# A change to a kernel

A Trainium2 kernel in Tile. Each change is traced through the code before it is run; then its result is given, and at the end why.

## The inputs

From the reference program:

~~~python
D_MODEL = 1024
BATCH = 1
SEQ = 1024
DEPTH = 2
N_A = DEPTH // 2
N_B = DEPTH - N_A
N_VRES = max(N_A - 1, 0)
HEAD_DIM = 64
N_HEADS = D_MODEL // HEAD_DIM
D_FF = 4 * D_MODEL
DECAY_LORA = 64
AAA_LORA = 64
MV_LORA = 32
GATE_LORA = 160
Q_BLOCK = 128
N_MOD = 6
NORM_EPS = 1e-6
GN_EPS = 64e-5
L2_EPS = 1e-12
kernel_name = 'yoco_rwkv7_fox_hybrid'
_drawn_inputs = setup_inputs
def setup_inputs(seed: int = 0) -> dict:
    key = jax.random.key(seed)
    keys = iter(jax.random.split(key, 48))
    f32 = jnp.float32
    def nrm(shape, scale):
        return jax.random.normal(next(keys), shape, f32) * scale
    def unif(shape, lo, hi):
        return jax.random.uniform(next(keys), shape, f32, lo, hi)
    D = D_MODEL
    return {
        'x': nrm((BATCH, SEQ, D), 1.0),
        'c': nrm((BATCH, D), 1.0),
        'mod_w': nrm((DEPTH, D, N_MOD * D), 0.2 * D ** -0.5),
        'mod_b': nrm((DEPTH, N_MOD * D), 0.01),
        'norm_mix_g': 1.0 + nrm((DEPTH, D), 0.02),
        'norm_mlp_g': 1.0 + nrm((DEPTH, D), 0.02),
        'mlp_up': nrm((DEPTH, D, D_FF), D ** -0.5),
        'mlp_down': nrm((DEPTH, D_FF, D), D_FF ** -0.5),
        'rw_mu': unif((N_A, 6, D), 0.0, 1.0),
        'rw_wr': nrm((N_A, D, D), D ** -0.5),
        'rw_wk': nrm((N_A, D, D), D ** -0.5),
        'rw_wv': nrm((N_A, D, D), D ** -0.5),
        'rw_wo': nrm((N_A, D, D), D ** -0.5),
        'rw_w0': unif((N_A, D), -6.0, 0.0),
        'rw_w1': nrm((N_A, D, DECAY_LORA), D ** -0.5),
        'rw_w2': nrm((N_A, DECAY_LORA, D), 0.1 * DECAY_LORA ** -0.5),
        'rw_a0': nrm((N_A, D), 0.1),
        'rw_a1': nrm((N_A, D, AAA_LORA), D ** -0.5),
        'rw_a2': nrm((N_A, AAA_LORA, D), 0.1 * AAA_LORA ** -0.5),
        'rw_g1': nrm((N_A, D, GATE_LORA), D ** -0.5),
        'rw_g2': nrm((N_A, GATE_LORA, D), GATE_LORA ** -0.5),
        'rw_kk': 0.85 + nrm((N_A, D), 0.02),
        'rw_ka': 1.0 + nrm((N_A, D), 0.02),
        'rw_rk': nrm((N_A, N_HEADS, HEAD_DIM), 0.1),
        'rw_lnw': 1.0 + nrm((N_A, D), 0.02),
        'rw_lnb': nrm((N_A, D), 0.01),
        'rw_v0': 1.0 + nrm((N_VRES, D), 0.02),
        'rw_v1': nrm((N_VRES, D, MV_LORA), D ** -0.5),
        'rw_v2': nrm((N_VRES, MV_LORA, D), 0.1 * MV_LORA ** -0.5),
        'kv_norm_g': 1.0 + nrm((D,), 0.02),
        'kv_mod_w': nrm((D, 2 * D), 0.2 * D ** -0.5),
        'kv_mod_b': nrm((2 * D,), 0.01),
        'kv_w': nrm((D, 2 * D + N_HEADS), D ** -0.5),
        'kv_fb': unif((N_HEADS,), 1.0, 5.0),
        'kv_kg': 1.0 + nrm((HEAD_DIM,), 0.02),
        'fx_wqg': nrm((N_B, D, 2 * D), D ** -0.5),
        'fx_qg': 1.0 + nrm((N_B, HEAD_DIM), 0.02),
        'fx_wo': nrm((N_B, D, D), D ** -0.5),
        'final_g': 1.0 + nrm((D,), 0.02),
    }
def setup_inputs(seed=0):
    import zlib
    import numpy as np
    out = dict(_drawn_inputs(seed))
    spreads = {}
    factors = {'norm_mix_g': 2.76,
     'rw_w1': 8.0,
     'rw_w2': 8.0,
     'rw_kk': 4.916,
     'rw_ka': 4.842,
     'rw_lnw': 5.403,
     'rw_lnb': 24.213,
     'kv_norm_g': 8.0,
     'kv_mod_b': 8.0,
     'kv_kg': 8.0,
     'fx_qg': 8.0,
     'final_g': 23.912,
     'norm_mlp_g': 3.259}
    for name, (base, spread) in spreads.items():
        noise = np.random.default_rng([zlib.crc32(name.encode()), seed]).standard_normal(out[name].shape)
        drawn = base * np.exp(spread * noise) if base else spread * noise
        out[name] = __import__('jax').numpy.asarray(drawn.astype(out[name].dtype))
    for name, factor in factors.items():
        out[name] = (out[name] * factor).astype(out[name].dtype)
    return out
~~~

## The kernel

This version passes the check below. Parts that the changes do not touch are left out, as marked.

~~~python
from contextlib import ExitStack
import concourse.bass as bass
import concourse.tile as tile
from concourse import mybir
F32 = mybir.dt.float32
F32R = mybir.dt.float32r
BF16 = mybir.dt.bfloat16
AF = mybir.ActivationFunctionType
ALU = mybir.AluOpType
AX = mybir.AxisListType
PSUM = bass.MemoryType.PSUM
T = 1024
HT = 512
D = 1024
KT = 8
NH = 16
HD = 64
# ... lines 18 to 22 left out
_COLS = [("modb0", 48), ("modb1", 48), ("kvmodb", 16), ("nmix0", 8), ("nmix1", 8), ("nmlp0", 8), ("nmlp1", 8),
         ("mu", 48), ("a0", 8), ("kk", 8), ("ka", 8), ("rk", 8), ("lnw", 8), ("lnb", 8),
         ("kvg", 8), ("fing", 8), ("kg", 1), ("qg", 1), ("c", 8), ("fb", 1)]
PC = {}
_o = 0
for _n, _w in _COLS:
    PC[_n] = _o
    _o += _w
NPRM = _o
_CC = [("ident", 128), ("ones", 128), ("blk", 128), ("tri", 128), ("tri64", 128), ("mask", 128), ("m16", 64),
# ... lines 33 to 39 left out
def consts():
# ... lines 41 to 48 left out
    put("blk", (p // 64 == f // 64))
# ... lines 50 to 57 left out
class K:
# ... lines 59 to 61 left out
    def tap(self, name, src):
        if name in self.dbg:
            self.nc.sync.dma_start(out=self.dbg[name], in_=src)
    def col(self, name, i=0, n=1):
        o = PC[name] + i
        return self.prm[:, o:o + n]
    def cst(self, name, w=None):
        o = CC[name]
        return self.cs[:, o:o + (w or dict(_CC)[name])]
    def t(self):
        return self.tp.tile([128, HT], F32, name="t", tag="t")
    def bank(self):
        p, tag, n = self.banks[self.nbank % len(self.banks)]
        self.nbank += 1
        return p.tile([128, HT], F32, name=tag, tag=tag, bufs=n)
    def small(self):
        p, tag, n = self.smalls[self.nsmall % len(self.smalls)]
        self.nsmall += 1
        return p.tile([128, HT], F32, name=tag, tag=tag, bufs=n)
    def load_w(self, src, shape=(128, KT, 128)):
        nc = self.nc
        raw = self.wp.tile(list(shape), F32, name="wraw", tag="wraw", bufs=self.NW[0])
        wh = self.wp.tile(list(shape), F32R, name="wh", tag="wh", bufs=self.NW[1])
        wl = self.wp.tile(list(shape), F32R, name="wl", tag="wl", bufs=self.NW[1])
        nc.sync.dma_start(out=raw, in_=src)
# ... lines 87 to 89 left out
    def mm3(self, ps, wh, wl, hs, k, first, last):
        mm = self.nc.tensor.matmul
        for p, (_, hh, hl) in zip(ps, hs):
            mm(out=p, lhsT=wh, rhs=hh[k], start=first, stop=False)
        for p, (_, hh, hl) in zip(ps, hs):
            mm(out=p, lhsT=wh, rhs=hl[k], start=False, stop=False)
        for p, (_, hh, hl) in zip(ps, hs):
            mm(out=p, lhsT=wl, rhs=hh[k], start=False, stop=last)
    def drain(self, g):
        for _ in g:
            pass
    def beside(self, g, other, n):
        due = 0.0
        while True:
            try:
                next(g)
            except StopIteration as e:
                return e.value
            due += n
            self.take(other, int(due))
            due -= int(due)
    def take(self, g, n):
        for _ in range(n):
            next(g, None)
    def proj(self, hs, src, mts, evac, lead=1):
        mts = list(mts)
        for g in [mts[:lead]] + [[m] for m in mts[lead:]]:
            w = [self.load_w(src(m)) for m in g]
            ps = [[self.bank() for _ in hs] for _ in g]
            for js in ([[j] for j in range(len(hs))] if len(g) > 1 else [range(len(hs))]):
                for k in range(KT):
                    for i in range(len(g)):
                        self.mm3([ps[i][j] for j in js], w[i][0][:, k], w[i][1][:, k], [hs[j] for j in js], k, k == 0, k == KT - 1)
                        yield
            for i, m in enumerate(g):
                for p, h in zip(ps[i], hs):
                    evac(m, h[0], p)
# ... lines 127 to 153 stand in the diff
        self.nc.vector.scalar_tensor_tensor(out=out, in0=sc, scalar=1.0, in1=g, op0=ALU.add, op1=ALU.mult)
    def newton(self, ps, eps, out, tmp):
        nc = self.nc
        nc.vector.scalar_tensor_tensor(out=tmp, in0=out, scalar=-0.5, in1=out, op0=ALU.mult, op1=ALU.mult)
        nc.vector.scalar_tensor_tensor(out=tmp, in0=ps, scalar=eps, in1=tmp, op0=ALU.add, op1=ALU.mult)
        nc.vector.scalar_tensor_tensor(out=out, in0=tmp, scalar=1.5, in1=out, op0=ALU.add, op1=ALU.mult)
    def rms(self, x, out, direct=False):
        self.drain(self.rms_g(x, out, direct))
    def rms_g(self, x, out, direct=False):
        nc = self.nc
        ps = self.small()
        for k in range(KT):
            sq = self.t()
            nc.scalar.activation(out=sq, in_=x[k], func=AF.Square)
            if direct or k % 4 == 0:
                acc = sq
            else:
                nc.gpsimd.tensor_tensor(out=acc, in0=acc, in1=sq, op=ALU.add)
            if direct or k % 4 == 3:
                nc.tensor.matmul(out=ps, lhsT=self.ones_d, rhs=acc, start=k < 4 and (k == 0 or not direct), stop=k == KT - 1)
                yield
        nc.scalar.activation(out=out, in_=ps, func=AF.Ln, bias=self.eps)
        nc.scalar.activation(out=out, in_=out, func=AF.Exp, scale=-0.5)
        self.newton(ps, self.eps, out, self.t())
    def normed(self, x, rs, A, sh, hh, hl):
        nc = self.nc
        for k in range(KT):
            t = self.t()
            nc.vector.scalar_tensor_tensor(out=t, in0=x[k], scalar=A[:, k:k + 1], in1=rs, op0=ALU.mult, op1=ALU.mult)
            nc.scalar.activation(out=hh[k], in_=t, func=AF.Identity, bias=sh[:, k:k + 1])
            nc.vector.scalar_tensor_tensor(out=hl[k], in0=t, scalar=sh[:, k:k + 1], in1=hh[k].bitcast(F32), op0=ALU.add, op1=ALU.subtract)
    def pool(self, es, name, bufs=1, side="left", space=None):
        kw = dict(space=space) if space else {}
        return es.enter_context(self.tc.tile_pool(name=name, bufs=bufs, side=side, **kw))
    def run(self, stop=99):
        tc, nc, ap = self.tc, self.nc, self.ap
        V, S = nc.vector, nc.scalar
        with ExitStack() as es:
# ... lines 192 to 195 left out
            nc.sync.dma_start(out=self.cs, in_=ap["cst"])
# ... lines 197 to 201 left out
            V.memset(self.ones_d, 1.0 / D)
            self.blk_m = cp.tile([128, 128], F32, name="blk_m")
            V.tensor_scalar(out=self.blk_m, in0=self.cst("blk"), scalar1=1.0 / HD, scalar2=None, op0=ALU.mult)
            self.identb = cp.tile([128, 128], BF16, name="identb")
            V.tensor_copy(out=self.identb, in_=self.cst("ident"))
            self.maskqk = cp.tile([128, 128], BF16, name="maskqk")
            V.tensor_copy(out=self.maskqk, in_=self.cst("maskqk"))
            self.cact = cp.tile([128, 8], F32, name="cact")
            S.activation(out=self.cact, in_=self.col("c", 0, 8), func=AF.Tanh, scale=0.5)
            V.tensor_scalar(out=self.cact, in0=self.cact, scalar1=0.5, scalar2=0.5, op0=ALU.mult, op1=ALU.add)
# ... lines 212 to 217 left out
            V.tensor_scalar(out=self.ka1, in0=self.col("ka", 0, 8), scalar1=-0.5, scalar2=1.0, op0=ALU.mult, op1=ALU.add)
            self.qg8 = cp.tile([128, 1], F32, name="qg8")
            V.tensor_scalar(out=self.qg8, in0=self.col("qg"), scalar1=-HD ** -0.5, scalar2=None, op0=ALU.mult)
            self.md = cp.tile([128, 112], F32, name="md")
            self.A = cp.tile([128, 40], F32, name="A")
            self.G = cp.tile([128, 32], F32, name="G")
            dr = es.enter_context(tc.tile_pool(name="dram", bufs=1, space=bass.MemoryType.DRAM))
            dt = lambda n, s, d=F32: dr.tile(s, d, name=n)
            for n in ("Rd", "kkd", "kpd", "bd", "VTd", "bvd", "yd", "Gd", "od"):
                setattr(self, n, dt(n, [KT, 128, T]))
            self.Vd = dt("Vd", [T, D])
# ... lines 229 to 256 left out
            def beside():
                yield from dense
                el.close()
                while self.ngated < KT:
                    yield
                self.xq = self.pool(e1, "x0", side="right")
                x[0] = self.load_x(self.xq, 0)
                self.hp = self.pool(ed, "hp", 8, side="right")
                self.mid = self.pool(eg, "mid", 3, side="right")
                hs = self.gated(0, self.hp)
                yield from self.proj([hs], wo, range(KT), self.residual(x, self.G[:, 0:8]), lead=2)
                yield from self.mlp(x, 0, (0,), self.hp, self.mid)
            m0 = beside()
            units(m0)
            xq, hp, md = self.xq, self.hp, self.mid
            er.close()
            if stop <= 2:
                return
            ex = es.enter_context(ExitStack())
            px = self.pool(ex, "px", space=PSUM)
            self.banks = [(pg, "pj", 2)] * 2 + [(px, "pk", 4)] * 4
            self.smalls = [(pg, "pms", 1), (px, "pmt", 1)]
            x[1] = self.load_x(self.pool(es, "x1"), 1)
# ... lines 280 to 286 stand in the diff
                m1 = self.mlp(x, 0, (1,), hp1, md)
                self.take(m1, 2)
                self.take(m0, self.ND[1])
# ... lines 290 to 299 stand in the diff
                self.gains(self.col("nmix1", 0, 8), self.mdc(1, 1), self.A[:, 16:24])
                self.gains(self.col("nmlp1", 0, 8), self.mdc(1, 4), self.A[:, 24:32])
                self.gains(self.col("kvg", 0, 8), self.md[:, 104:112], self.A[:, 32:40])
                self.take(m1, 100)
                rs = self.rs = [xq.tile([128, HT], F32, name=f"rs{j}") for j in range(2)]
                self.rms(x[0], rs[0])
                kv = self.norm_half(x, 0, rs[0], self.A[:, 32:40], self.md[:, 96:104], hp)
                self.drain(m1)
# ... lines 308 to 314 left out
            hp2 = self.pool(e3, "hp2", 8, side="right")
            q0 = []
            self.phase_kv(x, rs, kv, hp1, lambda: q0.append(self.norm_half(x, 0, rs[0], self.A[:, 16:24], self.mdc(1, 0), hp2)))
            eh.close()
            ex.close()
            if stop <= 4:
                return
            self.phase_fox(x, rs, q0[0], hp, pg)
            e3.close()
            self.phase_out(x, hp, pg, es)
    def norm_half(self, x, j, rs, A, sh, hp):
        hh = [hp.tile([128, HT], F32R, name="hh", tag="hh") for k in range(KT)]
# ... lines 327 to 338 stand in the diff
    GATE = True
    def tap_x(self, x, stop, at):
        if stop == at:
            for j in range(2):
                for k in range(KT):
                    self.nc.sync.dma_start(out=self.ap["out"][k][:, j * HT:(j + 1) * HT], in_=x[j][k])
        return stop == at
    def load_x(self, pool, j):
        x = [pool.tile([128, HT], F32, name=f"x{j}{k}") for k in range(KT)]
        for k in range(KT):
            self.nc.sync.dma_start(out=x[k], in_=self.ap["xT"][k][:, j * HT:(j + 1) * HT])
        return x
    def phase_rwkv(self, stop, es):
        tc, nc, ap = self.tc, self.nc, self.ap
        V, S, G = nc.vector, nc.scalar, nc.gpsimd
        hp1 = self.pool(es, "h1", side="right")
        ev = self.pool(es, "ev", 2, side="right")
        xj = self.pool(es, "xj", 8, side="right")
        al = hp1.tile([64, T], F32, name="al")
        lw = [hp1.tile([128, KT, n], F32, name=f"lw{n}{i}") for i, n in enumerate((64, 64, 160))]
# ... lines 359 to 373 stand in the diff
                    if j == 0:
                        G.memset(h[0][k][:, 0:1], 0.0)
                    else:
                        G.tensor_copy(out=h[1][k][:, 0:1], in_=h[0][k][:, HT:HT + 1])
                    t = self.t()
                    V.scalar_tensor_tensor(out=t, in0=x[j][k], scalar=self.A[:, k:k + 1], in1=rs[j], op0=ALU.mult, op1=ALU.mult)
# ... lines 380 to 416 stand in the diff
            for w, i, o in ((w1, 1, 0), (a1, 4, 64)):
                nc.tensor.matmul(out=ps[o:o + 64], lhsT=w[:, k], rhs=self.mix(h[j][k], xx, i, k), start=k == 0, stop=k == KT - 1)
# ... lines 419 to 424 stand in the diff
            for p, o, n in ((ps[0], 0, 128), (ps[1][96:128], 128, 32)):
                nc.tensor.matmul(out=p, lhsT=g1[:, k, o:o + n], rhs=xg, start=k == 0, stop=k == KT - 1)
                yield
        g = self.t()
        for a, p in ((g, ps[0]), (self.zt[96:128, s], ps[1][96:128])):
            S.activation(out=a, in_=p, func=AF.Tanh, scale=0.5)
            nc.gpsimd.tensor_scalar(out=a, in0=a, scalar1=0.5, scalar2=0.5, op0=ALU.mult, op1=ALU.add)
        nc.sync.dma_start(out=self.gad[:, s], in_=g)
    def stream(self, h, half, which, xj, ev, al):
        nc, ap = self.nc, self.ap
        V, S, PE = nc.vector, nc.scalar, nc.tensor
        ident = self.cst("ident")
        j = half
        s = slice(j * HT, (j + 1) * HT)
        def e(n, b=2):
            return ev.tile([128, HT], F32, name=n, tag=n, bufs=b)
        def evac_v(m, j, ps):
            v = e("e0")
            S.copy(out=v, in_=ps)
            nc.sync.dma_start(out=self.VTd[m][:, s], in_=v)
            pt = self.small()
            for i in range(4):
                PE.transpose(out=pt[:, i * 128:(i + 1) * 128], in_=v[:, i * 128:(i + 1) * 128], identity=ident)
            ptv = pt.rearrange("p (g c) -> p g c", c=HD)
            mean = ev.tile([128, 8], F32, name="vm", tag="vm")
            V.tensor_reduce(out=mean, in_=ptv, axis=AX.X, op=ALU.add)
# ... lines 451 to 460 left out
        def evac_k(m, j, ps):
            kkc = self.col("kk", m)
            a2 = ev.tile([64, 128], F32, name="a2", tag="a2")
            nc.sync.dma_start(out=a2, in_=ap["a2"][m])
            kr, kk, at, kp = e("e0"), e("e1"), e("e2", 1), e("e3", 1)
            S.copy(out=kr, in_=ps)
            S.activation(out=kk, in_=kr, func=AF.Square, scale=kkc)
            pn = self.small()
            PE.matmul(out=pn, lhsT=self.cst("blk"), rhs=kk, start=True, stop=True)
            V.tensor_scalar(out=kk, in0=pn, scalar1=1e-24, scalar2=None, op0=ALU.max)
            pa = self.small()
            PE.matmul(out=pa, lhsT=a2, rhs=al[:, s], start=True, stop=True)
            S.activation(out=at, in_=pa, func=AF.Tanh, scale=0.5, bias=self.a0h[:, m:m + 1])
            S.activation(out=kk, in_=kk, func=AF.Ln)
            S.activation(out=kk, in_=kk, func=AF.Exp, scale=-0.5)
            V.scalar_tensor_tensor(out=kk, in0=kr, scalar=kkc, in1=kk, op0=ALU.mult, op1=ALU.mult)
            S.activation(out=kp, in_=at, func=AF.Identity, scale=self.kah[:, m:m + 1], bias=self.ka1[:, m:m + 1])
            V.tensor_tensor(out=kp, in0=kp, in1=kr, op=ALU.mult)
            V.scalar_tensor_tensor(out=at, in0=at, scalar=1.0, in1=kk, op0=ALU.add, op1=ALU.mult)
            for dst, src in ((self.kkd, kk), (self.kpd, kp), (self.bd, at)):
                nc.sync.dma_start(out=dst[m][:, s], in_=src)
        mu, w, evac = ((3, "wv", evac_v), (0, "wr", evac_r), (2, "wk", evac_k))[which]
        hh, hl = [], []
        for k in range(KT):
            x = self.mix(h[j][k], self.shift(h[j][k]), mu, k)
            a = xj.tile([128, HT], F32R, name="xh", tag="xh")
            b = xj.tile([128, HT], F32R, name="xl", tag="xl")
# ... lines 488 to 490 left out
        yield from self.proj([(j, hh, hl)], lambda m: ap[w][m], range(KT), evac, lead=2)
# ... lines 492 to 495 left out
    def mix(self, h, xx, j, k):
        o = self.t()
        self.nc.vector.scalar_tensor_tensor(out=o, in0=xx, scalar=self.col("mu", j * 8 + k), in1=h[:, 1:HT + 1], op0=ALU.mult, op1=ALU.add)
        return o
    def phase_wkv(self, es):
        tc, nc, ap = self.tc, self.nc, self.ap
        V, S, G, PE = nc.vector, nc.scalar, nc.gpsimd, nc.tensor
        ident = self.cst("ident")
        H = (slice(0, 64), slice(64, 128))
        C = 8
        W = C * HD
        def where(u):
            j, g, q = u // 8, u % 8 // 2, u % 2
            return j, 2 * g, slice(j * HT + q * 256, j * HT + (q + 1) * 256)
        two = lambda a: a.rearrange("p (q t) -> p q t", q=2)
        pair = lambda d, p, ts: d[p:p + 2, :, ts].rearrange("q p t -> p q t")
        wp = self.pool(es, "wkv", 2)
        pm = self.pool(es, "pm", space=PSUM)
        def lng(n, shape, bufs=2):
            return wp.tile(shape, F32, name=n, tag=n, bufs=bufs)
        def bank(n, bufs=1):
            return pm.tile([128, 512], F32, name=n, tag=n, bufs=bufs)
        P = lng("P", [128, C, HD + 1], 1)
        V.memset(P[:, :, 0:1], 1.0)
        Dm, Dt = lng("Dm", [128, C, HD], 1), lng("Dt", [128, C, HD], 1)
        for d in (Dm, Dt):
            G.memset(d, 0.0)
        mask = self.cst("mask")[:, None, :]
        m16 = self.cst("m16")[:, None, :].broadcast_to([128, C, HD])
        c3 = lambda a: a.rearrange("p (c t) -> p c t", t=HD)
        def each(lhs, rhs, rows=64, r0=0, o0=0, n=64, ps=None):
            ps = ps if ps is not None else bank("pl", 2)
            for c in range(C):
                for e in range(2):
                    b, o = e * 64 + r0, e * 64 + o0
                    PE.matmul(out=ps[o:o + rows, c * n:(c + 1) * n], lhsT=lhs(b, c), rhs=rhs(b, c), start=True, stop=True)
# ... lines 532 to 535 left out
        def early(u, w):
            j, p, ts = where(u)
            w2 = lng("w2", [65, 2, 128], 1)
            nc.sync.dma_start(out=w2, in_=ap["w2"][p:p + 2].rearrange("q k n -> k q n"))
            ar = lng("ar", [128, 2, C, HD], 3)
            bk = lng("bk", [128, 2, C, HD])
            for dst, src in ((ar[:, 0], self.kkd), (bk[:, 0], self.bd), (bk[:, 1], self.kpd), (ar[:, 1], self.Rd)):
                nc.sync.dma_start(out=two(dst.rearrange("p c t -> p (c t)")), in_=pair(src, p, ts))
            sg, Pi = lng("sg", [128, W], 1), lng("Pi", [128, W], 1)
            ps = bank("pe")
            for i in range(4):
                t = ts.start + i % 2 * 128
                PE.matmul(out=ps[:, i * 128:(i + 1) * 128], lhsT=self.zt[0:65, t:t + 128], rhs=w2[:, i // 2], start=True, stop=True)
            yield
            S.activation(out=sg, in_=ps, func=AF.Tanh, scale=0.5)
            G.tensor_scalar(out=sg, in0=sg, scalar1=0.5, scalar2=0.5, op0=ALU.mult, op1=ALU.add)
            ps = bank("pe")
            for i in range(4):
                PE.matmul(out=ps[:, i * 128:(i + 1) * 128], lhsT=sg[:, i * 128:(i + 1) * 128], rhs=self.cst("tri64"), start=True, stop=True)
            yield
            S.activation(out=P[:, :, 1:], in_=c3(ps), func=AF.Exp, scale=-DECAY)
            S.activation(out=Pi, in_=ps, func=AF.Exp, scale=DECAY)
            pc = lng("pc", [128, C], 3)
            G.tensor_copy(out=pc, in_=P[:, :, HD])
            V.scalar_tensor_tensor(out=bk[:, 0], in0=bk[:, 0], scalar=0.5, in1=c3(Pi), op0=ALU.mult, op1=ALU.mult)
            V.scalar_tensor_tensor(out=ar[:, 0], in0=ar[:, 0], scalar=-1.0, in1=P[:, :, 0:64], op0=ALU.mult, op1=ALU.mult)
            lb = lng("lb", [128, C, HD])
            ps = yield from each(lambda b, c: bk[b:b + 64, 0, c], lambda b, c: ar[b:b + 64, 0, c], ps=bank("pe"))
            V.tensor_tensor(out=lb, in0=ps, in1=mask[:, :, 0:64].broadcast_to([128, C, HD]), op=ALU.mult)
            nc.sync.dma_start(out=self.Ld[u], in_=lb)
            kr = lng("kr", [128, W], 1)
            for i in range(2):
                q = slice(i * 4, i * 4 + 4)
                V.scalar_tensor_tensor(out=c3(kr)[:, q], in0=bk[:, 1, q], scalar=self.col("rk", p + i), in1=ar[:, 1, q], op0=ALU.mult, op1=ALU.mult)
            V.tensor_tensor(out=bk[:, 1], in0=bk[:, 1], in1=c3(Pi), op=ALU.mult)
            V.tensor_tensor(out=ar[:, 1], in0=ar[:, 1], in1=P[:, :, 1:], op=ALU.mult)
            lblk = lng("lblk", [64, 16, 16], 1)
# ... lines 573 to 576 left out
            ti = lng("ti", [64, 2, 16, 16], 1)
            tm = lng("tm", [64, 128], 1)
            t16 = ti[:, 0]
            G.memset(t16, 0.0)
            G.memset(t16.rearrange("p a b -> p (a b)")[:, 0:256:17], 1.0)
            for s in range(15):
                n, m = 15 - s, s + 1
                t3 = tm[:, :n * m].rearrange("p (a b) -> p a b", b=m)
                V.tensor_tensor(out=t3, in0=lblk[:, s, s + 1:, None].broadcast_to([64, n, m]), in1=t16[:, s:s + 1, :m].broadcast_to([64, n, m]), op=ALU.mult)
# ... lines 586 to 599 stand in the diff
            for i, dst in ((0, Dm), (1, Dt)):
                for h in range(2):
                    for b in range(4):
                        q = (h * 4 + b) * C
                        nc.sync.dma_start(out=dst[h * 64 + b * 16:h * 64 + (b + 1) * 16, :, b * 16:(b + 1) * 16],
                                          in_=self.T16d[u, i, q:q + C].rearrange("c (a b) -> a c b", b=16))
            v = lng("v", [128, C, HD])
# ... lines 607 to 612 stand in the diff
                for i in range(4):
                    for e in range(2):
                        PE.matmul(out=ps[H[e], i * 128:(i + 1) * 128], lhsT=bk[H[e], 1, q * 4 + i], rhs=ar[H[e], :, q * 4 + i], start=True, stop=True)
                yield
                V.tensor_tensor(out=lm[:, q * 4:(q + 1) * 4].rearrange("p c i t -> p c (i t)"), in0=ps.rearrange("p (c t) -> p c t", t=128),
                                in1=mask.broadcast_to([128, 4, 128]), op=ALU.mult)
            ps = yield from each(lambda b, c: bk[b:b + 64, 0, c], lambda b, c: ar[b:b + 64, 1, c])
            V.tensor_tensor(out=mb, in0=ps, in1=mask[:, :, 64:].broadcast_to([128, C, HD]), op=ALU.mult)
            bt, kt = lng("bt", [128, C, HD]), lng("kt", [128, C, HD])
            for i, dst in ((0, bt), (1, kt)):
                ps = yield from each(lambda b, c: bk[b:b + 64, i, c], lambda b, c: ident[b:b + 64, b:b + 64])
                S.copy(out=dst, in_=ps)
            l16 = lng("l16", [128, C, HD], 1)
            G.tensor_tensor(out=l16, in0=lb, in1=m16, op=ALU.mult)
            x1 = lng("x1", [128, C, HD], 1)
            tt = lng("tt", [128, C, HD])
            ta = lng("ta", [128, C, 32], 1)
            x2 = lng("x2", [128, C, 32], 1)
            ps = yield from each(lambda b, c: l16[b:b + 64, c], lambda b, c: Dm[b:b + 64, c])
            S.copy(out=x1, in_=ps)
            ps = yield from each(lambda b, c: Dt[b:b + 32, c, 0:32], lambda b, c: x1[b:b + 32, c, 0:32], rows=32, n=32)
            ps2 = yield from each(lambda b, c: x1[b:b + 64, c], lambda b, c: Dt[b:b + 64, c])
            for e in range(2):
                r = slice(e * 64, e * 64 + 32)
                V.tensor_tensor(out=ta[r], in0=ps[r], in1=Dm[r, :, 0:32], op=ALU.add)
            V.tensor_tensor(out=tt, in0=ps2, in1=Dt, op=ALU.add)
            ps = yield from each(lambda b, c: lb[b:b + 32, c, 32:64], lambda b, c: ta[b:b + 32, c], rows=32, o0=32, n=32)
            for e in range(2):
                r = slice(e * 64 + 32, e * 64 + 64)
                S.copy(out=x2[r], in_=ps[r])
            ps = yield from each(lambda b, c: x2[b:b + 32, c], lambda b, c: tt[b:b + 32, c, 32:64], rows=32, r0=32, n=32)
            for e in range(2):
                r = slice(e * 64, e * 64 + 32)
                S.copy(out=tt[r, :, 32:64], in_=ps[r])
            w.update(v=v, lm=lm, mb=mb, bt=bt, kt=kt, tt=tt)
        def chain(u, w):
            j, p, ts = where(u)
            ar, v, lm, mb, bt, kt, tt, pc = (w[n] for n in ("ar", "v", "lm", "mb", "bt", "kt", "tt", "pc"))
            yp = bank("py")
            old = self.sv[:, p:p + 2]
            begin, end = ts.start == 0, ts.stop == T
            pc = pc.rearrange("p (q c) -> p q c", q=2)
            def small(n, bufs=2):
                return lng(n, [128, 2, HD], bufs)
            def scaled(st, c):
                sp = small("sp")
                G.tensor_tensor(out=sp, in0=st, in1=pc[:, :, c:c + 1].broadcast_to([128, 2, HD]), op=ALU.mult)
                return sp
            def both(ps, lhs, rhs, start, stop):
                for e in range(2):
                    ins = PE.matmul(out=ps[H[e]], lhsT=lhs[H[e]], rhs=rhs[H[e]], start=start, stop=stop)
                return ins
            st = None if begin else old
            sp = None if begin else scaled(old, 0)
            for c in range(4):
                first, last = begin and c == 0, end and c == 3
                ps = bank("pq")[:, 0:128].rearrange("p (q d) -> p q d", q=2)
                for q in range(2):
                    i = q * 4 + c
                    ins = both(ps[:, q], lm[:, i, 0], v[:, i], True, first)
                    if not first:
                        ins = both(ps[:, q], ar[:, 0, i], st[:, q], False, True)
                xs = small("xs")
                yield ins, S.copy(out=xs, in_=ps)
                ps = bank("pq")[:, 0:128].rearrange("p (q d) -> p q d", q=2)
                for q in range(2):
                    ins = both(ps[:, q], tt[:, q * 4 + c], xs[:, q], True, True)
# ... lines 680 to 682 left out
                if not last:
                    ps = bank("pq")[:, 0:128].rearrange("p (q d) -> p q d", q=2)
                    st = small("st", 3) if c < 3 else old
                    for q in range(2):
                        i = q * 4 + c
                        both(ps[:, q], kt[:, i], v[:, i], True, False)
                        both(ps[:, q], bt[:, i], us[:, q], False, True)
                        if first:
                            ins2 = V.tensor_scalar(out=st[:, q], in0=ps[:, q], scalar1=pc[:, q, c:c + 1], scalar2=None, op0=ALU.mult)
                        else:
                            ins2 = V.scalar_tensor_tensor(out=st[:, q], in0=ps[:, q], scalar=pc[:, q, c:c + 1], in1=sp[:, q], op0=ALU.mult, op1=ALU.add)
                    if c < 3:
                        sp = scaled(st, c + 1)
                for q in range(2):
                    i = q * 4 + c
                    y = yp[:, i * HD:(i + 1) * HD]
                    if not first:
                        both(y, prev[:, q], ar[:, 1, i], True, False)
                    both(y, v[:, i], lm[:, i, 1], first, False)
                    ins = both(y, us[:, q], mb[:, i], False, True)
                yield ins, ins2
            w["y"] = y = lng("y", [128, W], 1)
# ... lines 705 to 707 left out
        def gate(u, w):
            j, p, ts = where(u)
            y, bv, rs = w["y"], self.t(), self.t()
            if u % 8 == 0:
                gate_a[j] = lng("ga", [128, W], 1)
                nc.sync.dma_start(out=gate_a[j], in_=self.gad[:, j * HT:(j + 1) * HT])
            ga = gate_a[j][:, ts.start - j * HT:ts.stop - j * HT]
            nc.sync.dma_start(out=two(bv), in_=pair(self.bvd, p, ts))
            S.activation(out=rs, in_=y, func=AF.Square)
            ps = self.small()
            PE.matmul(out=ps, lhsT=self.blk_m, rhs=rs, start=True, stop=True)
            yield
            S.activation(out=rs, in_=ps, func=AF.Ln, bias=self.gneps)
            S.activation(out=rs, in_=rs, func=AF.Exp, scale=-0.5)
            ps = self.small()
            for q in range(2):
                c = slice(q * 256, (q + 1) * 256)
                g2 = lng("g2", [128, 2, 128], 1)
                nc.sync.dma_start(out=g2[:, 0], in_=ap["g2"][p + q][0:128])
                nc.sync.dma_start(out=g2[96:128, 1], in_=ap["g2"][p + q][128:160])
                V.scalar_tensor_tensor(out=y[:, c], in0=y[:, c], scalar=self.col("lnw", p + q), in1=rs[:, c], op0=ALU.mult, op1=ALU.mult)
                V.scalar_tensor_tensor(out=y[:, c], in0=y[:, c], scalar=self.col("lnb", p + q), in1=bv[:, c], op0=ALU.add, op1=ALU.add)
                PE.matmul(out=ps[:, c], lhsT=g2[:, 0], rhs=ga, start=True, stop=False)
                PE.matmul(out=ps[:, c], lhsT=g2[96:128, 1], rhs=self.zt[96:128, ts], start=False, stop=True)
                yield
            V.tensor_tensor(out=y, in0=y, in1=ps, op=ALU.mult)
            nc.sync.dma_start(out=pair(self.yd, p, ts), in_=two(y))
            self.ngated += 1
        ws = [{} for _ in range(2 * KT)]
        def step(gens):
            for g in gens:
                g[2] += g[1]
                while g[2] >= 1:
# ... lines 741 to 748 stand in the diff
                    if u + 1 < 2 * KT:
                        yield from late(u + 1, ws[u + 1])
                    if u + 2 < 2 * KT:
                        yield from early(u + 2, ws[u + 2])
                pg = prep()
                gens = [[pg, self.PR, 0.0], [last, self.NG, 0.0], [beside, self.NA if u < 6 else self.NC if u < 8 else self.NB, 0.0]]
                ch = chain(u, ws[u])
                while True:
                    with tc.high_priority():
                        ins = next(ch, None)
                    if ins is None:
                        break
                    with ExitStack() as ea:
                        for i in ins:
                            if i is not None and self.GATE:
                                ea.enter_context(tc.issue_after(i.ins))
                        step(gens)
                self.drain(pg)
                self.drain(last)
                last = gate(u, ws[u])
            self.drain(last)
# ... lines 770 to 779 left out
    def residual(self, x, gain):
        def evac(m, j, ps):
            self.nc.vector.scalar_tensor_tensor(out=x[j][m], in0=ps, scalar=gain[:, m:m + 1], in1=x[j][m], op0=ALU.mult, op1=ALU.add)
        return evac
    def out_fox(self, x, j, hp):
# ... lines 785 to 791 left out
        yield from self.proj([(j, hh, hl)], lambda m: self.ap["fwo"][m], range(KT), self.residual(x, self.G[:, 16:24]))
    def mlp(self, x, l, js, hp, md):
        nc, ap = self.nc, self.ap
        hs = []
        for j in js:
            rs = md.tile([128, HT], F32, name="mr", tag="mr", bufs=2)
            yield from self.rms_g(x[j], rs)
            hs.append(self.norm_half(x, j, rs, self.A[:, 8 + 16 * l:16 + 16 * l], self.mdc(l, 3), hp))
        gain = self.G[:, 8 + 16 * l:16 + 16 * l]
        mid = {}
        def up(c):
            def evac(m, j, ps):
                h = mid[m, j] = md.tile([128, HT], F32R, name="mh", tag="mh"), md.tile([128, HT], F32R, name="ml", tag="ml")
                r = md.tile([128, HT], F32, name="mr", tag="mr", bufs=2)
# ... lines 806 to 808 left out
            yield from self.proj(hs, lambda m: ap["up"][l][m], range(c * 2, c * 2 + 2), evac, lead=2 if c == 0 else 1)
        def down(c):
            ms = [[(j, [mid[c * 2 + k, j][0] for k in range(2)], [mid[c * 2 + k, j][1] for k in range(2)]) for j in js]][0]
            evac = self.residual(x, gain)
            for q in range(2):
                wh, wl = self.load_w(ap["down"][l][c * 2 + q], (128, 2, 4, 128))
                for i in range(4):
                    ps = [self.bank() for _ in js]
# ... lines 817 to 819 left out
                    for j, p in zip(js, ps):
                        evac(q * 4 + i, j, p)
        yield from up(0)
        for c in range(1, 16):
            yield from up(c)
            yield from down(c - 1)
        yield from down(15)
    def evac_norm(self, ev, dst, gain, n):
        nc = self.nc
        V, S, PE = nc.vector, nc.scalar, nc.tensor
        st = []
        def f(m, j, ps):
            sq = ev.tile([128, HT], F32, name="sq", tag="sq")
            S.activation(out=sq, in_=ps, func=AF.Square)
            pn = self.small()
            PE.matmul(out=pn, lhsT=self.blk_m, rhs=sq, start=True, stop=True)
            st.append((m, j, ps, pn, ev.tile([128, HT], F32, name="rn", tag="rn"), sq))
# ... lines 837 to 840 left out
            for m, j, ps, pn, rn, sq in st:
                S.activation(out=rn, in_=rn, func=AF.Exp, scale=-0.5)
            for m, j, ps, pn, rn, sq in st:
                self.newton(pn, self.eps, rn, sq)
                V.scalar_tensor_tensor(out=sq, in0=ps, scalar=gain, in1=rn, op0=ALU.mult, op1=ALU.mult)
                o = [ev.tile([128, HT], F32R, name=t, tag=t) for t in ("qh", "ql")]
                self.split(*o, sq, nc.gpsimd)
                for d, src in zip(dst, o):
                    nc.sync.dma_start(out=d[m][:, j * HT:(j + 1) * HT], in_=src.bitcast(F32))
            st.clear()
        return f
    def query(self, hs, ev):
        nc = self.nc
        norm = self.evac_norm(ev, self.Qd, self.qg8, 1)
        def evac(m, j, ps):
            if m < KT:
                return norm(m, j, ps)
# ... lines 858 to 862 left out
    def phase_kv(self, x, rs, kv, hp1, q0):
        tc, nc, ap = self.tc, self.nc, self.ap
        V, S, PE = nc.vector, nc.scalar, nc.tensor
        ident = self.cst("ident")
        with ExitStack() as es:
            ev = self.pool(es, "evq", 2)
            self.rms(x[1], rs[1])
            def er(n, b=2):
                return ev.tile([128, HT], F32R, name=n, tag=n, bufs=b)
            norm = self.evac_norm(ev, self.K2d, self.col("kg"), 2)
# ... lines 873 to 912 left out
            pc = self.small()
# ... lines 914 to 937 left out
            self.drain(g)
    def phase_fox(self, x, rs, q0, hp, pg):
        q1 = self.norm_half(x, 1, rs[1], self.A[:, 16:24], self.mdc(1, 0), hp)
        with ExitStack() as ea:
            wp = self.pool(ea, "att0", 2)
            ev = self.pool(ea, "evq2", 2)
# ... lines 944 to 952 left out
            self.drain(q)
    def phase_out(self, x, hp, pg, es):
        with ExitStack() as em:
            md = self.pool(em, "mid1", 3, side="right")
# ... lines 957 to 970 left out
            self.drain(self.out_fox(x, 1, hp1))
            m1 = self.mlp(x, 1, (1,), hp1, md1)
            self.take(m1, 2)
            self.drain(m0)
        self.take(m1, 100)
        self.phase_final(x, 0)
        self.drain(m1)
# ... lines 978 to 982 left out
    def attend(self, half, wp, psa):
        tc, nc = self.tc, self.nc
        V, S, G, PE = nc.vector, nc.scalar, nc.gpsimd, nc.tensor
# ... lines 986 to 1017 left out
                o = psa.tile([128, 512], F32, name="ps", tag="ps", bufs=2)
# ... lines 1019 to 1035 left out
        def values(ops, j, Ps, o, e, then):
# ... lines 1037 to 1039 left out
            def products(k, th, tl):
                for i in range(2):
                    c = slice(i * 256, (i + 1) * 256)
                    PE.matmul(out=po, lhsT=va[:, k + i], rhs=th[:, c], start=k + i == 0, stop=False)
                    PE.matmul(out=po, lhsT=va[:, k + i], rhs=tl[:, c], start=False, stop=k + i == n - 1)
                if k + 2 < n:
                    return
                main, low = slice(e * 64, (e + 1) * 64), slice((1 - e) * 64, (2 - e) * 64)
                s = slice(j * 256, (j + 1) * 256)
                S.copy(out=o[main, s], in_=po[low])
                V.tensor_tensor(out=o[main, s], in0=po[main], in1=o[main, s], op=ALU.add)
                if then:
                    finish(*then)
# ... lines 1053 to 1104 left out
    def phase_final(self, x, j):
        nc = self.nc
        rs = self.rs[j]
# ... lines 1108 to 1171 left out
~~~

## The check

Each version is built for the chip and then run in the instruction-level simulator with its race detector on. The run must end, and the outputs must be finite and agree with the reference within bounds. A version can fail by a data race, a semaphore race, a deadlock, NaN or inf, wrong values, a read of memory that it has not written, or a refusal by the build. The simulator fills memory that was never written with NaN and refuses most reads of bytes that still belong to an earlier tile. Tile gives a tile its slot at its first write; tiles of one tag take their slots in the order in which the code first writes them, while other ready work may be reordered; a deadlock over slots is found when the kernel is built. The race detector takes semaphore waits and drains, with what follows from them, as order. Queue order serves between TensorE's matmuls and transposes, except in the row-tile case below; on another engine it does not order a compute instruction's write after an earlier compute instruction's read, whatever the distance. It also counts as data races, when nothing orders them, two engines on one PSUM bank and 32-partition quadrant, reads included; two matmuls from different row tiles of one tiling mode into one bank and quadrant; and two Pool instructions in which different Q7 cores both read or both write the same 16 partitions, the cores being counted from each operand's start partition. A wait on an engine's compute instruction covers its earlier compute instructions. Most reads of SBUF or PSUM bytes last written under another tensor's name are refused, padding included.

## Change 1, to the kernel above

~~~diff
--- before.py
+++ after.py
@@ -127,27 +127,26 @@
     def split(self, out_h, out_l, src, eng=None):
         self.nc.scalar.copy(out=out_h, in_=src)
         (eng or self.nc.vector).tensor_tensor(out=out_l, in0=src, in1=out_h.bitcast(F32), op=ALU.subtract)
-    def mod(self, src, n0, bcol, out, pool=False):
+    def mod(self, src, n0, bcol, out):
         nc = self.nc
         acc = self.mp.tile([128, D], F32, name="modacc", tag="modacc", bufs=1)
         for k in range(KT):
-            w = self.mp.tile([128, D], F32, name="modw", tag="modw", bufs=2)
+            w = self.mp.tile([128, D], F32, name="modw", tag="modw", bufs=self.nmw)
             nc.sync.dma_start(out=w, in_=src[k * 128:(k + 1) * 128, n0:n0 + D])
             ck = self.cact[:, k:k + 1]
             if k == 0:
                 nc.vector.tensor_scalar(out=acc, in0=w, scalar1=ck, scalar2=None, op0=ALU.mult)
-            elif pool:
-                nc.scalar.activation(out=w, in_=w, func=AF.Copy, scale=ck)
-                nc.gpsimd.tensor_tensor(out=acc, in0=acc, in1=w, op=ALU.add)
             else:
                 nc.vector.scalar_tensor_tensor(out=acc, in0=w, scalar=ck, in1=acc, op0=ALU.mult, op1=ALU.add)
+            yield
         ps = self.small()
         for i in range(8):
             nc.tensor.matmul(out=ps[:, i:i + 1], lhsT=acc[:, i * 128:(i + 1) * 128], rhs=self.cst("ones", 1), start=True, stop=True)
         nc.vector.tensor_tensor(out=out, in0=ps[:, 0:8], in1=self.prm[:, bcol:bcol + 8], op=ALU.add)
-    def layer_mod(self, l, j, pool=False):
+        yield
+    def layer_mod(self, l, j):
         o = l * 48 + j * 8
-        self.mod(self.ap["modw"][l], j * D, PC[f"modb{l}"] + j * 8, self.md[:, o:o + 8], pool)
+        return self.mod(self.ap["modw"][l], j * D, PC[f"modb{l}"] + j * 8, self.md[:, o:o + 8])
     def mdc(self, l, j):
         return self.md[:, l * 48 + j * 8:l * 48 + j * 8 + 8]
     def gains(self, g, sc, out):
@@ -280,7 +279,7 @@
             eh = es.enter_context(ExitStack())
             hp1 = self.pool(eh, "hp1", 8)
             with ExitStack() as e2:
-                self.mp = self.pool(e2, "mp")
+                self.mp, self.nmw = self.pool(e2, "mp"), 2
                 hs = self.gated(1, hp1)
                 self.take(m0, self.ND[0])
                 self.drain(self.proj([hs], wo, range(KT), self.residual(x, self.G[:, 0:8]), lead=2))
@@ -290,10 +289,10 @@
                 self.drain(m0)
                 self.take(m1, 40)
                 for j in range(6):
-                    self.layer_mod(1, j)
+                    self.drain(self.layer_mod(1, j))
                     self.take(m1, 40)
                 for j in range(2):
-                    self.mod(ap["kvmodw"], j * D, PC["kvmodb"] + j * 8, self.md[:, 96 + j * 8:104 + j * 8])
+                    self.drain(self.mod(ap["kvmodw"], j * D, PC["kvmodb"] + j * 8, self.md[:, 96 + j * 8:104 + j * 8]))
                     self.take(m1, 40)
                 for o, j in ((16, 2), (24, 5)):
                     V.tensor_scalar(out=self.G[:, o:o + 8], in0=self.mdc(1, j), scalar1=1.0, scalar2=None, op0=ALU.add)
@@ -327,12 +326,15 @@
         hl = [hp.tile([128, HT], F32R, name="hl", tag="hl") for k in range(KT)]
         self.normed(x[j], rs, A, sh, hh, hl)
         return j, hh, hl
-    N0 = 17
+    N0 = 8
+    NMW = 6
+    NS0 = 20
+    NS = 2.5
     NA = 3.1
     NW = (2, 2)
     NB = 5.0
     NC = 2.4
-    NP = 0
+    NP = (3, 2, 2)
     PR = 2.2
     NG = 0.8
     ND = (20, 40)
@@ -359,15 +361,13 @@
         h = [None, [hp1.tile([128, HT + 1], F32, name=f"hb{k}") for k in range(KT)]]
         with ExitStack() as eh, ExitStack() as ep:
             hp0 = self.pool(eh, "h0", side="right")
-            self.mp = self.pool(eh, "mp", side="right")
+            self.mp, self.nmw = self.pool(eh, "mp", side="right"), self.NMW
             pa = self.pool(ep, "pa", space=PSUM)
             banks = self.banks
             self.banks = banks * 2 + [(pa, "pk", 4)] * 4
             h[0] = [hp0.tile([128, HT + 1], F32, name=f"ha{k}") for k in range(KT)]
             xp = self.pool(ep, "xin")
             x = [self.load_x(xp, 0), None]
-            for t, n in zip(lw, ("w1", "a1", "g1")):
-                nc.gpsimd.dma_start(out=t, in_=ap[n])
             rs = [xp.tile([128, HT], F32, name=f"rs{j}") for j in range(2)]
             def norm(j):
                 for k in range(KT):
@@ -380,37 +380,52 @@
                     S.activation(out=h[j][k][:, 1:], in_=t, func=AF.Identity, bias=self.mdc(0, 0)[:, k:k + 1])
             G.memset(self.zt[64:65], 1.0)
             self.rms(x[0], rs[0], True)
-            self.layer_mod(0, 1)
+            self.drain(self.layer_mod(0, 1))
             self.gains(self.col("nmix0", 0, 8), self.mdc(0, 1), self.A[:, 0:8])
-            self.layer_mod(0, 0)
+            self.drain(self.layer_mod(0, 0))
+            for t, n in zip(lw, ("w1", "a1", "g1")):
+                nc.gpsimd.dma_start(out=t, in_=ap[n])
             norm(0)
-            x[1] = self.load_x(xp, 1)
-            self.drain(self.stream(h, 0, 0, xj, ev, al))
-            self.rms(x[1], rs[1])
-            norm(1)
-            self.layer_mod(0, 2)
-            self.drain(self.lora(h, 0, lw, al))
-            self.layer_mod(0, 3)
-            self.drain(self.stream(h, 0, 1, xj, ev, al))
-            for j in (4, 5):
-                self.layer_mod(0, j)
+            def second():
+                x[1] = self.load_x(xp, 1)
+                yield from self.rms_g(x[1], rs[1])
+                norm(1)
+                for i in (2, 3, 4, 5):
+                    yield from self.layer_mod(0, i)
+            def products():
+                k = self.stream(h, 0, 2, xj, ev, al)
+                yield from self.both(self.lora_wa(h, 0, lw, al), k, 1)
+                yield from k
+                yield from self.both(self.lora_g(h, 0, lw), self.stream(h, 0, 1, xj, ev, al), 4)
+            p = products()
+            self.take(p, self.NS0)
+            self.beside(second(), p, self.NS)
             V.tensor_scalar(out=self.G[:, 0:8], in0=self.mdc(0, 2), scalar1=1.0, scalar2=None, op0=ALU.add)
             V.tensor_scalar(out=self.G[:, 8:16], in0=self.mdc(0, 5), scalar1=1.0, scalar2=None, op0=ALU.add)
             self.gains(self.col("nmlp0", 0, 8), self.mdc(0, 4), self.A[:, 8:16])
+            self.drain(p)
             self.banks = banks
-            k0 = self.stream(h, 0, 2, xj, ev, al)
-            self.take(k0, self.N0)
+            v0 = self.stream(h, 0, 0, xj, ev, al)
+            self.take(v0, self.N0)
         def beside():
-            yield from k0
+            yield from v0
             yield from self.stream(h, 1, 0, xj, ev, al)
-            yield from self.lora(h, 1, lw, al)
+            yield from self.lora_wa(h, 1, lw, al)
+            yield from self.lora_g(h, 1, lw)
             for i in (1, 2):
                 yield from self.stream(h, 1, i, xj, ev, al)
         return beside()
-    def lora(self, h, j, lw, al):
+    def both(self, a, b, n):
+        for _ in a:
+            yield
+            for _ in range(n):
+                if next(b, 0) is None:
+                    yield
+        yield from b
+    def lora_wa(self, h, j, lw, al):
         nc, S = self.nc, self.nc.scalar
         s = slice(j * HT, (j + 1) * HT)
-        w1, a1, g1 = lw
+        w1, a1, _ = lw
         ps = self.bank()
         for k in range(KT):
             xx = self.shift(h[j][k])
@@ -419,6 +434,10 @@
                 yield
         S.activation(out=self.zt[0:64, s], in_=ps[0:64], func=AF.Tanh)
         S.copy(out=al[:, s], in_=ps[64:128])
+    def lora_g(self, h, j, lw):
+        nc, S = self.nc, self.nc.scalar
+        s = slice(j * HT, (j + 1) * HT)
+        g1 = lw[2]
         ps = [self.bank() for _ in range(2)]
         for k in range(KT):
             xg = self.mix(h[j][k], self.shift(h[j][k]), 5, k)
@@ -586,14 +605,7 @@
                 V.tensor_tensor(out=t16[:, s + 1:, :m], in0=t16[:, s + 1:, :m], in1=t3, op=ALU.add)
             V.tensor_copy(out=ti[:, 1], in_=t16.rearrange("p a b -> p b a"))
             nc.sync.dma_start(out=self.T16d[u].rearrange("i q f -> q i f"), in_=ti.rearrange("p i a b -> p i (a b)"))
-            bv = lng("bv", [128, W], 1)
-            nc.sync.dma_start(out=two(bv), in_=pair(self.VTd, p, ts))
-            ps = bank("pe")
-            PE.matmul(out=ps, lhsT=self.cst("blk"), rhs=kr, start=True, stop=True)
-            yield
-            V.tensor_tensor(out=bv, in0=ps, in1=bv, op=ALU.mult)
-            nc.sync.dma_start(out=pair(self.bvd, p, ts), in_=two(bv))
-            w.update(ar=ar, bk=bk, lb=lb, pc=pc)
+            w.update(ar=ar, bk=bk, lb=lb, pc=pc, kr=kr)
         def late(u, w):
             j, p, ts = where(u)
             ar, bk, lb = w["ar"], w["bk"], w["lb"]
@@ -607,6 +619,13 @@
             for i in range(4):
                 q, e = divmod(i, 2)
                 nc.sync.dma_start(out=v[H[e], q * 4:(q + 1) * 4], in_=self.Vd[ts, (p + q) * 128 + e * 64:(p + q) * 128 + (e + 1) * 64].rearrange("(c s) d -> s c d", s=64))
+            bv = lng("bv", [128, W], 1)
+            nc.sync.dma_start(out=two(bv), in_=pair(self.VTd, p, ts))
+            ps = bank("pl", 2)
+            PE.matmul(out=ps, lhsT=self.cst("blk"), rhs=w["kr"], start=True, stop=True)
+            yield
+            V.tensor_tensor(out=bv, in0=ps, in1=bv, op=ALU.mult)
+            nc.sync.dma_start(out=pair(self.bvd, p, ts), in_=two(bv))
             lm, mb = lng("lm", [128, C, 2, HD]), lng("mb", [128, C, HD])
             for q in range(2):
                 ps = bank("pl", 2)
@@ -741,8 +760,8 @@
                     g[2] -= 1
                     next(g[0], None)
         def units(beside):
-            for g in (early(0, ws[0]), late(0, ws[0]), early(1, ws[1])):
-                self.beside(g, beside, self.NP)
+            for g, n in ((early(0, ws[0]), self.NP[0]), (late(0, ws[0]), self.NP[1]), (early(1, ws[1]), self.NP[2])):
+                self.beside(g, beside, n)
             last = iter(())
             for u in range(2 * KT):
                 def prep():
~~~

### Trace

1. Hunks, in diff order.
- `mod`/`layer_mod` become generators. The `pool` branch goes, and `modw` takes `self.nmw` buffers.
- `run` sets `nmw` to 2 and drains the eight mod calls.
- Constants: `N0` 17→8, `NMW` 6, `NS0` 20, `NS` 2.5, `NP` a tuple.
- `phase_rwkv`: `lw` loads move later. The half-0 order becomes lora_wa with stream 2 (k), lora_g with stream 1 (r), then stream 0 (v) last, with `second()` run beside. Touches tags t, xh/xl, wh, banks, small.
- `lora` is split in two and `both` is added.
- wkv: the `bv`/`bvd` product moves from `early` (bank "pe") to `late` (bank "pl"), reading `w["kr"]`.
- `units` interleaves `beside` at 3, 2, 2.

2. Generator calls. Is a mod call left undrained? `self.drain(self.layer_mod(0, 1))`, `(0, 0)`, the loops in `run`, and `yield from self.layer_mod(0, i)` for 2..5 run each body. `self.mp, self.nmw` is assigned before each use. `mod` ends its use of `ps` before its last yield, so no small slot is held across a yield there. `modacc` has one buffer and the mods run one after another.

3. Space: `modw` grows by 4 × 4 KiB. In `phase_rwkv` the temporary pools are xin (16 × 2 + 2 × 2 = 36 KiB), h0 (about 16.3 KiB) and mp (4 + 24 = 28 KiB), about 80.3 KiB in all. Later, with hp1, ev and xj still open for the dense generator, the printed tiles of the wkv pool come to about 86 KiB: ar 12, bk 8, lm 8, seven tags of 4 (lb, v, mb, bt, kt, tt, and sg with Pi), the rest about 30. That later phase already fits, so the new peak stays under it. `kr` and `bv` keep their sizes.

4. `products()`: is `al` written before evac_k reads it? `lora_wa` yields after each of two matmuls per k, 16 in all. `both(..., 1)` alternates: a#1, b#1, …, a#16, b#16. a#17 runs `S.copy(out=al[:, s], ...)` and ends. Only then does `yield from b` resume k for its 17th step, where proj (lead=2, 8 × 2 yields) calls evac_k on m = 0, 1. So the write precedes the read. The second `yield from k` meets an exhausted generator.

5. `second()` beside it: `rms_g` holds a `small()` tile across its two yields. Could evac_k ask for the same slot meanwhile? `take(p, 20)` covers pairs 1–10. `second` step 1 reaches the first rms yield, then 2 steps of p (pair 11); step 2 reaches the second yield, then 3 steps (to 25). Step 3 finishes newton and norm(1). evac_k first occurs at step 33 of p. The rms tile is finished in the code before any evac, with no overlap.

6. Tag t: lora_wa's `xx` stays live over a yield while k's first step makes 8 shift and 8 mix tiles. That needs about 3 live slots. Unchanged code holds gate's `bv` and `rs` across yields while lora makes its `xx` and mix tiles, needing 4. The pool's count is left out, but the new demand is below that.

7. Banks: lora_g holds two banks while r makes all its 64 steps. `self.banks = banks * 2 + [(pa, "pk", 4)] * 4` includes four pk slots. r's tiles are freed by their own evacs in order, none of which needs lora_g. Tag xh/xl: r starts after k is exhausted, and v0 after `self.drain(p)`, so 8 buffers suffice. Tags wh/wl see one proj at a time.

8. Leaving the `with`: h0 closes after `self.take(v0, self.N0)`. v0's first step built all 8 hh/hl from `h[0]`, so later steps read only xj tiles. `norm(1)` copied `h[0]`'s last column inside `second()`, before the close.

9. The tight point: late(0) reads `self.Vd[ts, ...]` and now `self.VTd` for m = 0, 1. Has the code written them yet? v0 evacuates m = 0, 1 on its 17th step, and 8 are taken. early(0) yields after the w2 matmuls, after the tri64 matmuls and, as its use with `yield from` suggests, at least once in `each` (its body is partly left out). At least three yields × `NP[0]` = 3 give at least 9, and 8 + 9 = 17. The 17th step falls after early(0)'s third yield, before late(0) begins. Evac therefore precedes both DMAs. More yields in `each` would only help.

10. Later v tiles: late(0) has at least 11 yields × 2 = 22, early(1) at least 3 × 2 = 6, so v0 stands at 45 or more. late(2) needs m = 3, step 33; late(4) needs m = 5, step 49, and chain 0 adds about 37. Both are covered.

11. Half 1: early(8), traced in chain 6, needs `kkd` m = 0, 1 at dense step 64 + 64 + 32 + 64 + 17 = 241. With 12 steps a chain, chains 0–5 add 222, which gives at least 45 + 222 = 267. At 17 + 222 = 239 the former code reached it only inside chain 6, so the margin grew. Dense ends at 288, in chain 6; `while self.ngated < KT` then holds it until gate(7), in chain 8. The former code also waited there, so m0's position in the `run` interleavings is unchanged.

12. `kr` with one buffer now lives until late. The order is early(0), late(0), early(1), then late(u+1) before early(u+2). Each `kr` is read before the next is first written, and `w.update(..., kr=kr)` supplies the name. No slot cycle.

13. `bvd`: late(u) writes it; gate(u) is created after chain(u) and reads it. In late, the "pl" bank takes a full-row matmul after row-tile users, but its slot is freed only after their reader, which is a wait. VectorE reads one PSUM operand and one SBUF operand, legal. early reads kkd, bd, kpd and Rd of half 0, all written when `p` is drained; zt is complete too.

14. Pool neighbours: lora_g keeps its two tensor_scalars in the same order; nothing new on Pool touches its tiles. Moving the `lw` DMAs leaves them ahead of lora's first read.

15. Weighing: no fault found. The riskiest access is late(0)'s read of `Vd`/`VTd`, closed by `self.beside(g, beside, n)` with at least 8 + 9 = 17 steps. Residual doubt lies in slot scheduling over unprinted buffer counts. A pass is forecast.

Verdict before the run: it passes the check (chance of passing: 85 in 100).

### Result

The version passed the check.

## Why change 1 passed

A near version read memory that it had not written, or went out of bounds:

~~~text
RuntimeError: Attempt to read data for sbuf tensor al_134 (id: 24) accessed memory that's uninitialized
~~~

From that version to this one:

~~~diff
--- before.py
+++ after.py
@@ -327,5 +327,5 @@
         self.normed(x[j], rs, A, sh, hh, hl)
         return j, hh, hl
-    N0 = 2
+    N0 = 8
     NMW = 6
     NS0 = 20
@@ -395,5 +395,5 @@
             def products():
                 k = self.stream(h, 0, 2, xj, ev, al)
-                yield from self.both(self.lora_wa(h, 0, lw, al), k, 2)
+                yield from self.both(self.lora_wa(h, 0, lw, al), k, 1)
                 yield from k
                 yield from self.both(self.lora_g(h, 0, lw), self.stream(h, 0, 1, xj, ev, al), 4)
~~~

The weak place is the weave `self.both(self.lora_wa(h, 0, lw, al), k, 1)`. `lora_wa` yields 16 times (two matmuls for each of 8 k), and its 17th call runs `S.copy(out=al[:, s], in_=ps[64:128])`. Stream k, with `lead=2`, also yields 16 times before its 17th call runs `evac_k`, whose matmul reads `al[:, s]`. At one k step per `lora_wa` step, k has made 16 steps when `lora_wa` ends, so the write comes first in the code and Tile orders the read after it.

With `2`, the near version's k reaches its 17th step inside the ninth `lora_wa` step, before the copy is traced. No write stands before the read for Tile to wait on, and the message names `al` as uninitialized. The rule comes from the code's trace order and the check.

The near version's `N0 = 2` likely hid a second fault: 2 + 4 × 3 = 14 stream steps before `late(0)` reads `self.Vd`, which v0 writes on step 17 (not run; part of `each` and `evac_v` is left out). Here 8 + 4 × 3 = 20.

On a chip. No chip run of this version is shown, and a pass in the simulator leaves that open.

The trace in hindsight. The forecast was right. Step 4 decided it: its 16 alternating pairs and evac on the 17th k step recount correctly, and the near version's failure confirms that this is the ordering at stake. Step 9's 8 + 9 = 17 holds as a lower bound, as do step 10's 45 and step 11's 267; step 11's 241 and 288 recount. Step 9 named a different riskiest access; the run that failed broke at step 4's place. Steps 3, 6 and 7 leaned on unprinted buffer counts or tile sizes, step 13 on the left-out `evac_r`, steps 9 to 11 on the left-out part of `each`, and steps 10 and 11 also on the left-out lines of `chain`. The pass settles the doubt over slots and space for this build.

To carry over. When Python generators are interleaved by step ratios, count the yields before the producer's write and before the consumer's first read: a read that the code issues before its write gets no dependency from Tile.
